# A change to a kernel

A Trainium2 kernel in Tile. Each change is traced through the code before it is run; then its result is given, and at the end why.

## The inputs

From the reference program:

~~~python
D_MODEL = 1024
BATCH = 1
SEQ = 512
DEPTH = 2
N_MIXERS = 2
EPS = 1e-6
NEG_INF = -1e30
HG_HEADS = 8
HG_DK = 128
HG_DV = D_MODEL // HG_HEADS
HG_CHUNK = 64
NSA_HEADS = 16
NSA_KV = 4
NSA_GROUP = NSA_HEADS // NSA_KV
NSA_HD = D_MODEL // NSA_HEADS
CMP_LEN = 32
CMP_STRIDE = 16
SEL_LEN = 64
SEL_TOPK = 16
WINDOW = 512
Q_BLOCK = 32
FORCED_SCORE = 1e4
D_FF = 2816
CONV_W = 3
DEPTH_2 = 1
FFN_RES_WEIGHT = 0.5
CONV_DIM = D_MODEL
CONV_K = 3
GLA_HEADS = 4
GLA_DK = D_MODEL // 2 // GLA_HEADS
GLA_DV = D_MODEL // GLA_HEADS
GLA_QK = GLA_HEADS * GLA_DK
GLA_V = GLA_HEADS * GLA_DV
GATE_RANK = 16
GATE_TAU = 16.0
CHUNK = 64
IN_SIZES = (CONV_DIM, CONV_DIM, CONV_DIM, GLA_QK, GLA_QK, GLA_V, GATE_RANK, GLA_V, D_MODEL, D_MODEL)
IN_COLS = sum(IN_SIZES)
SPLIT_POINTS = tuple(int(s) for s in np.cumsum(IN_SIZES)[:-1])
_drawn_inputs = setup_inputs
def setup_inputs(seed=0):
    out = dict(first_inputs(seed))
    for name, value in second_inputs(seed + 1).items():
        if name != "x":
            out[name + "_2"] = value
    return out
def setup_inputs(seed=0):
    import zlib
    import numpy as np
    out = dict(_drawn_inputs(seed))
    spreads = {}
    factors = {'norm_mix': 4.277,
     'norm_ffn': 4.864,
     'hg_gnorm': 8.0,
     'nsa_cmp_pe': 4.323,
     'ffn_conv_b': 7.454,
     'norm_ffn1_g_2': 5.104,
     'norm_mix_g_2': 2.9,
     'gate_b_2': 4.664,
     'gla_norm_g_2': 96.659,
     'norm_ffn2_g_2': 36.008,
     'final_norm_g_2': 20.286}
    for name, (base, spread) in spreads.items():
        noise = np.random.default_rng([zlib.crc32(name.encode()), seed]).standard_normal(out[name].shape)
        drawn = base * np.exp(spread * noise) if base else spread * noise
        out[name] = __import__('jax').numpy.asarray(drawn.astype(out[name].dtype))
    for name, factor in factors.items():
        out[name] = (out[name] * factor).astype(out[name].dtype)
    return out
~~~

## The kernel

This version passes the check below. Parts that the changes do not touch are left out, as marked.

~~~python
import heapq
from contextlib import ExitStack
import numpy as np
import concourse.bacc as bacc
import concourse.bass as bass
import concourse.tile as tile
from concourse import mybir
from concourse.bass_utils import run_bass_kernel_spmd
from concourse.masks import make_identity
F32 = mybir.dt.float32
F32R = mybir.dt.float32r
I32 = mybir.dt.int32
AF = mybir.ActivationFunctionType
OP = mybir.AluOpType
AX = mybir.AxisListType
D = 1024
S = 512
KT = 8
DFF = 2816
FT = 22
EPS = 1e-6
HALVES = ((0, 256), (256, 512))
FULL = ((0, 512),)
# ... lines 24 to 26 left out
MARKS = None
class Task:
    def __init__(self, gen):
        self.gen = gen
        self.done = False
class Weave:
    def __init__(self):
        self.t = 0.0
        self.q = []
        self.n = 0
        self.busy = False
    def spawn(self, gen, delay=0.0):
        task = Task(gen)
        self.n += 1
        heapq.heappush(self.q, (self.t + delay, self.n, task))
        return task
    def _run(self, task):
        self.busy = True
        blocked = False
        try:
            dt = next(task.gen)
            blocked = dt is None
            self.n += 1
            heapq.heappush(self.q, (self.t + (0.3 if blocked else dt), self.n, task))
        except StopIteration:
            task.done = True
        self.busy = False
        return blocked
    def pe(self, c):
        self.t += c
        if not self.busy:
            while self.q and self.q[0][0] <= self.t:
                self._run(heapq.heappop(self.q)[2])
    def wait(self, task):
        assert not self.busy
        while not task.done:
            i = next(i for i, e in enumerate(self.q) if e[2] is task)
            self.q[i] = self.q[-1]
            self.q.pop()
            heapq.heapify(self.q)
            if self._run(task):
                i = min((e for e in self.q if e[2] is not task), key=lambda e: (e[0], e[1]))
                self.q.remove(i)
                heapq.heapify(self.q)
                self._run(i[2])
    def wait_in(self, task):
        while not task.done:
            yield None
class Builder:
    def __init__(self, tc, I, out, ctx):
        self.tc = tc
        self.nc = tc.nc
        self.I = I
        self.out = out
        self.wv = Weave()
        self.sb = ctx.enter_context(tc.tile_pool(name="sb", bufs=1))
        self.ps = ctx.enter_context(tc.tile_pool(name="ps", bufs=1, space=bass.MemoryType.PSUM))
        ctx.enter_context(tc.manual_schedule())
        self.nm = 0
    def mark(self, name):
        if MARKS is not None:
            n = self.nc.get_next_instruction_name()
            MARKS.append((int("".join(c for c in str(n) if c.isdigit())), name))
    def t(self, shape, tag, bufs=1, dt=F32):
        self.nm += 1
        return self.sb.tile(shape, dt, name=f"{tag}_{self.nm}", tag=tag, bufs=bufs)
    def big(self, tag, dt=F32):
        return self.t([128, 8, 512], tag, 1, dt)
    def w2(self, dt=F32):
        return self.t([128, 512], "w2", W2_BUFS, dt)
    def pg(self, shape=None):
        self.nm += 1
        return self.ps.tile(shape or [128, 512], F32, name=f"pg_{self.nm}", tag="g", bufs=4)
    def pa(self, i, shape=None):
        self.nm += 1
        return self.ps.tile(shape or [128, 512], F32, name=f"pa{i}_{self.nm}", tag=f"a{i}", bufs=1)
    def w_init(self, blocks):
        self.wb = blocks
        self.w_dma_i = self.w_split_i = self.w_use_i = self.w_done_i = 0
        self.w_raw = {}
        self.w_hl = {}
        self.w_task = {}
        self.w_hold = False
        self.w_held = []
    def w_dma(self):
        i = self.w_dma_i
        if i >= len(self.wb):
            return
        self.w_dma_i += 1
        ap, r0, nk, c0, ncol = self.wb[i]
        raw = self.t([128, nk, ncol], "raw", RAW_BUFS)
        src = ap[r0 * 128:(r0 + nk) * 128, c0:c0 + ncol].rearrange("(k p) m -> p k m", p=128)
        self.nc.sync.dma_start(raw, src)
        self.w_raw[i] = raw
# ... lines 121 to 127 left out
        raw = self.w_raw.pop(i)
# ... lines 129 to 140 left out
    def w_start(self):
        self.w_dma()
        self.w_dma()
        for i in range(HL_BUFS):
            self.w_task[i] = self.wv.spawn(self.w_split(i))
    def w_get(self, want):
        i = self.w_use_i
        assert self.wb[i][1:] == want[1:] and str(self.wb[i][0]) == str(want[0]), (self.wb[i], want)
        self.w_use_i += 1
        self.wv.wait(self.w_task.pop(i))
        return self.w_hl.pop(i)
    def w_done(self, delay=0.7):
        i = self.w_done_i + HL_BUFS
        self.w_done_i += 1
        if i < len(self.wb):
            if self.w_hold:
                self.w_held.append(i)
            else:
                self.w_task[i] = self.wv.spawn(self.w_split(i), delay)
    def w_release(self, n=None):
        self.w_hold = n is not None
        for i in self.w_held[:n]:
            self.w_task[i] = self.wv.spawn(self.w_split(i), 0.7)
        self.w_held = self.w_held[n:] if n else []
    def mm3(self, o, wh, wl, xh, xl, first, last):
        mm = self.nc.tensor.matmul
        mm(o, wh, xh, start=first, stop=False)
        mm(o, wh, xl, start=False, stop=False)
        mm(o, wl, xh, start=False, stop=last)
# ... lines 170 to 222 left out
    def split(self, h, l, src, engine="act"):
        if engine == "act":
            self.nc.scalar.activation(h, src, AF.Copy)
        else:
            self.nc.vector.tensor_copy(h, src)
        self.nc.vector.tensor_tensor(l, src, h.bitcast(F32), op=OP.subtract)
    def norm_new(self, double=None):
        self.n_double = double
        self.n_acc = [[self.w2() for _ in range(KT - NPE + 1)] for _ in range(1 if double is None else 2)]
    def norm_add(self, k, lo, hi):
        nc = self.nc
        for i, acc in enumerate(self.n_acc):
            sc = 1.0 if i == 0 else self.n_double[:, k:k + 1]
            x = self.x[:, k, lo:hi]
            if k == 0 or k >= NPE:
                sq = acc[0 if k == 0 else k - NPE + 1]
                nc.scalar.activation(sq[:, lo:hi], x, AF.Square, scale=sc)
            else:
                sq = self.w2()
                nc.scalar.activation(sq[:, lo:hi], x, AF.Square, scale=sc)
                nc.gpsimd.tensor_tensor(acc[0][:, lo:hi], acc[0][:, lo:hi], sq[:, lo:hi], op=OP.add)
    def norm_sum(self, lo, hi, ps, accs):
        mm = self.nc.tensor.matmul
        for j in range(lo // 128, hi // 128):
            c = slice(j * 128, j * 128 + 128)
            for i, acc in enumerate(accs):
                mm(ps[:, c], acc[:, c], self.ones, start=i == 0, stop=i == len(accs) - 1)
                self.wv.pe(0.22)
    def rstd(self, ps, lo, hi):
        nc = self.nc
        a, b = lo // 128, hi // 128
        r = self.t([128, 4], "rstd", 6)
        sums = ps.rearrange("p (j m) -> p j m", m=128)[:, a:b, 0]
        nc.scalar.activation(r[:, a:b], sums, AF.Sqrt, bias=self.eps, scale=1.0 / D)
        nc.vector.reciprocal(r[:, a:b], r[:, a:b])
        return r
    def bcast(self, ps, r, lo, hi):
        for j in range(lo // 128, hi // 128):
            self.nc.tensor.matmul(ps[:, j * 128:j * 128 + 128], r[:, j:j + 1].to_broadcast([128, 128]),
                                  self.ident, start=True, stop=True)
            self.wv.pe(0.22)
# ... lines 264 to 291 left out
        ps = self.pa(0)
# ... lines 293 to 323 left out
    def norm_tiles(self, tags):
        return self.big(tags[0], F32R), self.big(tags[1], F32R)
    def consts(self):
        nc = self.nc
        self.ident = self.t([128, 128], "ident")
        make_identity(nc, self.ident)
        self.ones = self.t([128, 128], "ones")
        nc.vector.memset(self.ones, 1.0)
        self.eps = self.t([128, 1], "eps")
        nc.vector.memset(self.eps, EPS)
    def params(self):
        I, nc = self.I, self.nc
# ... lines 336 to 365 left out
    def P(self, name, off=0, n=8):
        c = self.pcol[name] + off
        return self.PT[:, c:c + n]
# ... lines 369 to 384 left out
    def ada_cols(self, layer, j, acc, pai):
        nc = self.nc
        p = self.pa(pai, [128, 4, 128])
        for i in range(4):
            nc.tensor.transpose(p[:, i, :], acc[:, i * 128:i * 128 + 128], self.ident)
            self.wv.pe(0.11)
        c = layer * 48 + j * 4
        nc.vector.tensor_reduce(self.mod[:, c:c + 4], p, AX.X, OP.add)
        nc.vector.tensor_tensor(self.mod[:, c:c + 4], self.mod[:, c:c + 4], self.P("ada_b", c, 4), op=OP.add)
    def ada_mac(self, acc, w, k, first):
        nc = self.nc
        if first:
            nc.vector.tensor_scalar(acc, w, self.cact[:, k:k + 1], None, op0=OP.mult)
        else:
            nc.vector.scalar_tensor_tensor(acc, w, self.cact[:, k:k + 1], acc, op0=OP.mult, op1=OP.add)
    def ada_first_load(self):
        self.ada0 = []
        src = self.I["ada_w"][0].rearrange("(k p) m -> p k m", p=128)
        for i, j in enumerate((2, 3, 0, 1)):
            w = self.big(f"b{i}")
            for k in (0, 4):
                self.nc.sync.dma_start(w[:, k:k + 4], src[:, k:k + 4, j * 512:j * 512 + 512])
            self.ada0.append((j, w))
    def ada_first(self):
        self.mod = self.t([128, 96], "mod")
        for i, (j, w) in enumerate(self.ada0):
            acc = self.w2()
            for k in range(KT):
                self.ada_mac(acc, w[:, k, :], k, k == 0)
            self.ada_cols(0, j, acc, i % 2)
# ... lines 415 to 417 left out
        tiles = []
        def load():
            if todo:
                j, k = todo.pop(0)
                w = self.w2()
                self.nc.scalar.dma_start(w, src[:, k, j * 512:j * 512 + 512])
                tiles.append(w)
# ... lines 425 to 436 left out
    def m(self, layer, which, k=None):
        c = layer * 48 + which * 8
        return self.mod[:, c:c + 8]
    def gs(self, name, layer, which):
        t = self.t([128, 8], "gs", 3)
        self.nc.vector.scalar_tensor_tensor(t, self.m(layer, which), 1.0, self.P(name, layer * 8),
                                            op0=OP.add, op1=OP.mult)
        return t
    def resid(self, first_mt, scale, norm):
        nc = self.nc
        def ev(m, p, lo, hi):
            mt = first_mt + m
            x = self.x[:, mt, lo:hi]
            sc = scale if isinstance(scale, float) else scale[:, mt:mt + 1]
            if scale == 1.0 and isinstance(scale, float):
                nc.vector.tensor_tensor(x, p[:, :hi - lo], x, op=OP.add)
            else:
                nc.vector.scalar_tensor_tensor(x, p[:, :hi - lo], sc, x, op0=OP.mult, op1=OP.add)
            if norm:
                self.norm_add(mt, lo, hi)
# ... lines 457 to 467 left out
        def ev(m, p, lo, hi):
            base(m, p, lo, hi)
            if m == 1:
                after_half(lo, hi)
        jobs[-1] = (b, ev)
        self.fm(X, jobs, halves=True, last_delay=W_DELAY)
    def norm_to(self, gs, sh=None, double=None, tags=("hTh", "hTl")):
        st = {}
        def begin():
            self.norm_new(double)
            st["X"], after, st["tasks"] = self.next_norm(gs, sh, tags)
            return after
        return begin, st
    def next_norm(self, gs, sh=None, tags=("hTh", "hTl")):
        X = self.norm_tiles(tags)
        tasks = []
        def after(lo, hi):
            prev = tasks[-1] if tasks else None
            tasks.append(self.wv.spawn(self.norm_half(X, lo, hi, gs, sh, prev)))
        return X, after, tasks
# ... lines 488 to 508 left out
    def hg_core(self, pair, v, o, B, done, gated, gain):
# ... lines 510 to 518 left out
        def scores(s, a, m):
            p = self.pa(a, [128, 4, 128])
            for c in range(4):
                cc = slice(c * 128, c * 128 + 128)
                mm(p[:, c, :], s["k"][:, cc], s["q"][:, cc], start=True, stop=True)
                self.wv.pe(0.22)
            nc.vector.copy_predicated(ch(s["sc"]), self.hg_mask[m], p)
# ... lines 526 to 535 left out
        while m < 128:
# ... lines 537 to 539 left out
            for a, s in enumerate(st):
                nb = 512 // (2 * m)
                T = s["T"].rearrange("p (b h) -> p b h", h=2)
# ... lines 543 to 556 left out
        for a, s in enumerate(st):
# ... lines 558 to 570 left out
            S_ = self.w2().rearrange("p (c d) -> p c d", d=128)
# ... lines 572 to 610 left out
    def hgrn(self, X, waits):
# ... lines 612 to 616 left out
        B = [self.big("b2"), self.big("b3")]
        def ev_v(i):
            def ev(t, p):
                nc.scalar.activation(v[:, t, i * 256:i * 256 + 256], p[:, :256], AF.Copy)
            return ev
        done, gated = set(), set()
        gain = self.P("hg_gnorm", 0, 1)
        tasks = []
        sl = lambda i: B[i // 8][:, i % 8, :]
        def pair_qf(pair, first=False):
            if pair >= 2:
                self.wv.wait(tasks[pair - 2])
            base = (pair % 2) * 6
            def ev_q(m, p, lo, hi):
                nc.scalar.activation(sl(base + m * 3)[:, lo:hi], p[:, :hi - lo], AF.Copy)
            def ev_f(m, p, lo, hi):
                h = pair * 2 + m
                f, k = sl(base + m * 3 + 2)[:, lo:hi], sl(base + m * 3 + 1)[:, lo:hi]
                nc.scalar.activation(f, p[:, :hi - lo], AF.Sigmoid)
                nc.scalar.activation(k, p[:, :hi - lo], AF.Sigmoid, scale=-1.0)
                nc.vector.tensor_scalar(f, f, self.lb1[:, h:h + 1], self.lb[:, h:h + 1], op0=OP.mult, op1=OP.add)
                nc.vector.tensor_scalar(k, k, self.lb1[:, h:h + 1], None, op0=OP.mult)
# ... lines 639 to 641 left out
            def core():
                if prev is not None:
                    yield from self.wv.wait_in(prev)
                yield from self.hg_core(pair, v, o, B, done, gated, gain)
            tasks.append(self.wv.spawn(core(), 1.0))
        self.hg_v = False
        pair_qf(0, True)
# ... lines 649 to 657 left out
        def ev_g(i):
            def ev(m, p, lo, hi):
                h = i * 2 + m
                if h in done:
                    s_ = self.w2()
                    nc.scalar.activation(s_, p, AF.Silu)
                    nc.vector.scalar_tensor_tensor(o[:, h, :], o[:, h, :], gain, s_, op0=OP.mult, op1=OP.mult)
                else:
                    gated.add(h)
                    nc.scalar.activation(o[:, h, :], p, AF.Silu)
            return ev
# ... lines 669 to 677 left out
    ROUNDS = ((0, 6), (6, 14), (14, 22))
    def ffn_blocks(self, up, down):
        out = []
        for a, b in self.ROUNDS:
            for t in range(a, b, 2):
                out += [(up, 0, 8, t * 128, 256), (up, 0, 8, DFF + t * 128, 256)]
            out += [(down, a, b - a, i * 256, 256) for i in range(4)]
        return out
    def ffn(self, X, waits, up, down, scale, after, conv=None):
# ... lines 687 to 689 left out
        for r, (a, b) in enumerate(self.ROUNDS):
            self.mark('  up%d' % r)
            mh, ml = self.big("b0", F32R), self.big("b1", F32R)
            for t in range(a, b, 2):
                act = {}
                edge = {}
                def ev_a(m, p, lo, hi):
# ... lines 697 to 706 left out
                    c = act[m, 1]
                    w = lambda j: cw[:, j * FT + f:j * FT + f + 1]
                    nc.scalar.activation(c[:, lo:hi], p[:, :n], AF.Identity, scale=w(2), bias=cb[:, f:f + 1])
                    for j, d in ((1, 1), (0, 2)):
                        nc.vector.scalar_tensor_tensor(c[:, lo + d:hi], p[:, :n - d], w(j), c[:, lo + d:hi],
                                                       op0=OP.mult, op1=OP.add)
                    if lo:
# ... lines 714 to 716 left out
                        nc.vector.scalar_tensor_tensor(c[:, lo:lo + 1], e[:, 1:2], w(1), c[:, lo:lo + 1],
                                                       op0=OP.mult, op1=OP.add)
                    elif hi < S:
                        edge[m] = self.t([128, 2], "edge", 2)
                        nc.vector.tensor_copy(edge[m], p[:, n - 2:n])
                    nc.scalar.activation(s_[:, lo:hi], c[:, lo:hi], AF.Silu)
                def ev_v(m, p, lo, hi):
                    s_ = act[m, 0]
                    f = t - a + m
                    nc.vector.tensor_tensor(s_[:, lo:hi], s_[:, lo:hi], p[:, :hi - lo], op=OP.mult)
                    self.split(mh[:, f, lo:hi], ml[:, f, lo:hi], s_[:, lo:hi])
# ... lines 728 to 735 left out
    NSA_COLS = (1792, 2304, 2560, 1024, 1280, 1536, 2048, 0, 256, 512, 768)
    def nsa_tables(self):
        nc = self.nc
        self.E = self.w2()
        nc.gpsimd.iota(self.E, pattern=[[-1, 512]], base=384, channel_multiplier=1,
                       allow_small_or_imprecise_dtypes=True)
        nc.gpsimd.affine_select(self.E, self.E, pattern=[[-1, 512]], compare_op=OP.is_ge, fill=1e33,
                                base=384, channel_multiplier=1)
        self.Ec = self.t([128, 4, 32], "Ec")
        nc.gpsimd.iota(self.Ec, pattern=[[128, 4], [-16, 32]], base=0, channel_multiplier=1,
                       allow_small_or_imprecise_dtypes=True)
        nc.vector.tensor_scalar(self.Ec, self.Ec, -15.5, None, op0=OP.add)
        nc.gpsimd.affine_select(self.Ec, self.Ec, pattern=[[128, 4], [-16, 32]], compare_op=OP.is_ge,
                                fill=1e33, base=-31, channel_multiplier=1)
        self.hm = self.t([128, 4], "hm")
# ... lines 751 to 754 left out
        nc.vector.memset(self.tm0, 1.0)
        nc.gpsimd.affine_select(self.tm0, self.tm0, pattern=[[0, 1]], compare_op=OP.is_ge, fill=0.0,
                                base=-31, channel_multiplier=1)
        self.zero = self.t([128, 1], "zero")
        nc.vector.memset(self.zero, 0.0)
        I = self.I
        self.cw1, self.cw2, self.cpe = [], [], []
        small = self.w2()
        for c in range(2):
# ... lines 764 to 773 left out
            pp = self.pa(c)
            nc.tensor.transpose(pp[:64, :32], pe, self.ident[:32, :32])
            pt = self.t([128, 32], f"cpe_{c}")
            nc.vector.tensor_copy(pt[0:64], pp[:64, :32])
            nc.scalar.activation(pt[64:128], pp[:64, :32], AF.Copy)
            self.cw1.append(w1)
            self.cw2.append(w2)
            self.cpe.append(pt)
    def nsa_compress(self, U, kcp, vcr):
        nc, mm = self.nc, self.nc.tensor.matmul
        for c in range(2):
            p = self.pa(0)
# ... lines 786 to 801 left out
            if c == 0:
                mm(p2[:64, :128], self.cw2[0], hid, start=True, stop=True)
                self.wv.pe(0.22)
                nc.scalar.activation(kcp[0:64], p2[:64, :128], AF.Copy)
                nc.scalar.activation(kcp[64:128], p2[:64, :128], AF.Copy)
            else:
                for g in range(4):
                    mm(p2[:, g * 64:g * 64 + 64], hid[:64, g * 128:g * 128 + 128], self.cw2[1], start=True, stop=True)
                    self.wv.pe(0.43)
                pv = p2[:, :256].rearrange("p (g d) -> p g d", g=4)
                nc.scalar.activation(vcr[:, :, 0:64], pv, AF.Copy)
                nc.vector.tensor_tensor(vcr[:, :, 64:128], pv, vcr[:, :, 0:64].bitcast(F32), op=OP.subtract)
    def nsa(self, X, waits):
        nc, mm, wv = self.nc, self.nc.tensor.matmul, self.wv
        w = self.I["nsa_w_in"][0]
        blk = lambda c: (w, 0, 8, c, 48 if c == 2560 else 256)
        slope = [2.0 ** (-8.0 * (h + 1) / 16) for h in range(16)]
        V = self.t([128, 2, 4, 4, 128], "b0", 1, F32R)
        K = self.t([128, 2, 4, 512], "b1", 1, F32R)
        Q = self.big("b2")
        U = self.t([128, 2, 4, 512], "b3")
# ... lines 823 to 825 left out
        def ev_v(br):
            def ev(t, p):
                pv = p[:, :256].rearrange("p (g d) -> p g d", g=4)
                nc.scalar.activation(V[:, br, t, :, 0:64], pv, AF.Copy)
                nc.vector.tensor_tensor(V[:, br, t, :, 64:128], pv, V[:, br, t, :, 0:64].bitcast(F32),
                                        op=OP.subtract)
            return ev
        def ev_gate(m, p, lo, hi):
            gf = self.w2()
            nc.scalar.activation(gf[:48], p[:48], AF.Sigmoid)
            pt = self.pa(0)
            for t in range(4):
                nc.tensor.transpose(pt[:, t * 48:t * 48 + 48], gf[:48, t * 128:t * 128 + 128], self.ident[:48, :48])
                wv.pe(0.11)
            nc.vector.tensor_copy(gt.rearrange("p t c -> p (t c)"), pt[:, :192])
            g0 = gt[:, 0].rearrange("p (h c) -> p h c", c=3)[:, :, 0]
            nc.vector.tensor_scalar(g0, g0, self.tm0, None, op0=OP.mult)
        def ev_c(c):
            def ev(m, p, lo, hi):
                pv = p.rearrange("p (n l) -> p n l", l=16)
                for e in range(2):
                    r = slice(e * 64, e * 64 + 64)
                    g = m * 2 + e
                    uv = U[:, c, g].rearrange("p (n l) -> p n l", l=16)
                    pe = self.cpe[c][r]
                    nc.vector.tensor_tensor(uv[0:64], pv[r], pe[:, None, 0:16].to_broadcast([64, 32, 16]), op=OP.add)
                    nc.vector.tensor_tensor(uv[64:128, 0:31], pv[r, 1:32],
                                            pe[:, None, 16:32].to_broadcast([64, 31, 16]), op=OP.add)
            return ev
        def ev_k(br):
            def ev(m, p, lo, hi):
                e0, e1 = m * 2, m * 2 + 1
                tmp = self.w2(F32R)
                nc.scalar.activation(K[0:64, br, e0], p[0:64], AF.Copy)
                nc.vector.tensor_tensor(K[64:128, br, e0], p[0:64], K[0:64, br, e0].bitcast(F32), op=OP.subtract)
                nc.scalar.activation(tmp[64:128], p[64:128], AF.Copy)
                nc.vector.tensor_tensor(K[64:128, br, e1], p[64:128], tmp[64:128].bitcast(F32), op=OP.subtract)
                nc.vector.tensor_copy(K[0:64, br, e1], tmp[64:128])
            return ev
        nc.gpsimd.memset(U[64:128, :, :, 496:512], 0.0)
        self.tm(X, [(blk(1792), ev_v(0)), (blk(2304), ev_v(1))], halves=True, waits=waits)
        self.fm(X, [(blk(2560), ev_gate)])
        self.fm(X, [(blk(1024), ev_c(0))])
        self.fm(X, [(blk(1280), ev_c(1))])
        comp = wv.spawn(self.nsa_compress(U, kcp, vcr), 1.5)
        self.fm(X, [(blk(1536), ev_k(0))])
        self.fm(X, [(blk(2048), ev_k(1))])
        cmpT = {}
        def cmp_probs(g):
            bias = self.w2()
            bv = bias.rearrange("p (t h n) -> p t h n", t=4, h=4)
            for i in range(4):
                nc.gpsimd.tensor_scalar(bv[:, :, i], self.Ec, slope[g * 4 + i], 0.0, op0=OP.mult, op1=OP.add)
            z = self.w2()
            z3 = z.rearrange("p (a n) -> p a n", n=32)
            zv = z.rearrange("p (t h n) -> p t h n", t=4, h=4)
            for e in range(2):
                p = self.pa(e)
                r = slice(e * 64, e * 64 + 64)
                pv_ = p[:, :256].rearrange("p (t h n) -> p t h n", t=4, h=2)
                for t in range(4):
                    for i in range(2):
                        mm(pv_[:, t, i], Q[r, g * 2 + i, t * 128:t * 128 + 128], kcp[r, g * 32:g * 32 + 32],
                           start=True, stop=True)
                        wv.pe(0.06)
                nc.vector.tensor_tensor(zv[:, :, e::2], pv_, bv[:, :, e::2], op=OP.add)
            mn = self.t([128, 16], "cst", 4)
            nc.vector.tensor_reduce(mn, z3, AX.X, OP.min)
            yield 1.0
            nc.vector.tensor_tensor(z3, z3, mn[:, :, None].to_broadcast([128, 16, 32]), op=OP.subtract)
            nc.scalar.activation(z, z, AF.Exp, scale=-1.0)
            yield 1.5
            se = self.t([128, 16], "cst", 4)
            nc.vector.tensor_reduce(se, z3, AX.X, OP.add)
            nc.vector.reciprocal(se, se)
            gv = gt.rearrange("p t (h c) -> p t h c", c=3)[:, :, g * 4:g * 4 + 4, 0]
            sv = se.rearrange("p (t h) -> p t h", t=4)
            nc.vector.tensor_tensor(sv, sv, gv, op=OP.mult)
            yield 0.5
            nc.vector.tensor_tensor(z3, z3, se[:, :, None].to_broadcast([128, 16, 32]), op=OP.mult)
            yield 1.0
            p = self.pa(1)
            for t in range(4):
                nc.tensor.transpose(p[:, t * 128:t * 128 + 128], z[:, t * 128:t * 128 + 128], self.ident)
                wv.pe(0.11)
            cmpT[g] = self.w2()
            nc.scalar.activation(cmpT[g], p, AF.Copy)
        qA, qB, qslots = {}, {}, []
        def pack(h):
            A, B_ = qslots[h % 6]
            r = slice((h % 2) * 64, (h % 2) * 64 + 64)
            o = slice(64 - (h % 2) * 64, 128 - (h % 2) * 64)
            src = Q[r, h // 2, :]
            nc.scalar.activation(A[r], src, AF.Copy)
            nc.gpsimd.tensor_copy(A[o], A[r])
            nc.vector.tensor_tensor(B_[r], src, A[r].bitcast(F32), op=OP.subtract)
            nc.gpsimd.tensor_copy(B_[o], B_[r])
            qA[h], qB[h] = A, B_
        NTc = self.t([128, 2, 512], "hmask")
        def bias_of(h):
            nc.gpsimd.tensor_scalar(NTc[:, h % 2, :], self.E, slope[h], 0.0, op0=OP.mult, op1=OP.add)
        def packs():
            for h in range(4):
                pack(h)
                if h < 2:
                    bias_of(h)
                yield 1.5
        units = [(h, br) for h in range(16) for br in range(2)]
        n_units = len(units)
        scr, P_, stat, po = [], {}, {}, {}
        def qk(u):
            h, br = units[u]
            g = h // 4
            mn = self.t([128, 4], "mn", 3)
            se = self.t([128, 4], "se", 3)
            zs = scr[u % 3]
            p01 = None
            for t in range(4):
                n = t * 128 + 128
                np_ = max(n, 256)
                if t == 0:
                    p01 = self.pg()
                    p = p01[:, 0:256]
                elif t == 1:
                    p = p01[:, 256:512]
                else:
                    p = self.pg()
                tk = slice(t * 128, t * 128 + 128)
                mm(p[:, :np_], qA[h][:, tk], K[:, br, g, :np_], start=True, stop=False)
                mm(p[:, :np_], qB[h][:, tk], K[:, br, g, :np_], start=False, stop=True)
                wv.pe(np_ * 0.00085)
                z = zs[t]
                nc.vector.tensor_tensor_reduce(z, p[:, :n], NTc[:, h % 2, 384 - 128 * t:512], 1.0, 3e38,
                                               op0=OP.add, op1=OP.min, accum_out=mn[:, t:t + 1])
                nc.scalar.activation(z, z, AF.Exp, scale=-1.0, bias=mn[:, t:t + 1], accum_out=se[:, t:t + 1])
            stat[u] = se
        def scale(u):
            h, br = units[u]
            se = stat.pop(u)
            f = self.t([128, 4], "pf", 3)
            nc.vector.reciprocal(f, se)
            nc.vector.tensor_tensor(f, f, gt[:, :, h * 3 + 1 + br], op=OP.mult)
            for t in range(4):
                z = scr[u % 3][t]
                nc.gpsimd.tensor_scalar(z, z, f[:, t:t + 1], self.zero, op0=OP.mult, op1=OP.add)
        PTA, PTB = [], []
        def tr(u):
            pa = scr[u % 3]
            b = u % 2
            pA = self.pa(0, [128, 2, 256])
            for t in range(2):
                for j in range(t + 1):
                    nc.tensor.transpose(pA[:, j, t * 128:t * 128 + 128], pa[t][:, j * 128:j * 128 + 128], self.ident)
                    wv.pe(0.11)
            h_, l_ = PTA[b]
            for (j, c) in ((0, slice(0, 256)), (1, slice(128, 256))):
                nc.scalar.activation(h_[:, j, c], pA[:, j, c], AF.Copy)
                nc.vector.tensor_tensor(l_[:, j, c], pA[:, j, c], h_[:, j, c].bitcast(F32), op=OP.subtract)
            h_, l_ = PTB[b]
            for jj in range(2):
                pB = self.pa(1 + jj, [128, 2, 256])
                for j in (jj * 2, jj * 2 + 1):
                    for t in range(2 if j < 3 else 1):
                        tt = 2 + t if j < 3 else 3
                        nc.tensor.transpose(pB[:, j % 2, (tt - 2) * 128:(tt - 2) * 128 + 128],
                                            pa[tt][:, j * 128:j * 128 + 128], self.ident)
                        wv.pe(0.11)
                if jj == 0:
                    nc.scalar.activation(h_[:, 0:2], pB, AF.Copy)
                    nc.vector.tensor_tensor(l_[:, 0:2], pB, h_[:, 0:2].bitcast(F32), op=OP.subtract)
                else:
                    for (j, c) in ((2, slice(0, 256)), (3, slice(128, 256))):
                        nc.scalar.activation(h_[:, j, c], pB[:, j - 2, c], AF.Copy)
                        nc.vector.tensor_tensor(l_[:, j, c], pB[:, j - 2, c], h_[:, j, c].bitcast(F32),
                                                op=OP.subtract)
        cmpP, cmpV = {}, {}
        def cmp_split(g):
            ph, pl = self.w2(F32R), self.w2(F32R)
            self.split(ph, pl, cmpT.pop(g))
            vp = self.t([128, 4, 128], "w2", W2_BUFS, F32R)
            nc.gpsimd.tensor_tensor(vp, vcr[:, g, None, :].to_broadcast([128, 4, 128]).bitcast(F32),
                                    self.hm[:, :, None].to_broadcast([128, 4, 128]), op=OP.mult)
            cmpP[g], cmpV[g] = (ph, pl), vp
        def pv(u):
            h, br = units[u]
            g, b = h // 4, u % 2
            if br == 0:
                po[h] = self.pa(3) if h % 2 == 0 else self.pg()
            p = po[h]
            for X_, lo, nj in ((PTA[b], 0, 2), (PTB[b], 256, 4)):
                for j in range(nj):
                    vv = V[:, br, j, g, :]
                    for i in range(2):
                        mm(p[:, lo:lo + 256], vv, X_[i][:, j, :], start=br == 0 and lo == 0 and j == 0 and i == 0,
                           stop=False)
                    wv.pe(0.22)
            if br == 1:
                ph, pl = cmpP[g]
                vv = cmpV[g][:, h % 4, :]
                mm(p, vv, ph, start=False, stop=False)
                mm(p, vv, pl, start=False, stop=True)
                wv.pe(0.43)
                r = slice((h % 2) * 64, (h % 2) * 64 + 64)
                tmp = self.w2()
                nc.scalar.activation(tmp[64:128], p[0:64], AF.Copy)
                nc.vector.tensor_tensor(Q[r, h // 2, :], tmp[64:128], p[64:128], op=OP.add)
                del po[h]
        def ev_q(i):
            def ev(m, p, lo, hi):
                nc.scalar.activation(Q[:, i * 2 + m, :], p, AF.Copy, scale=-0.125)
                if i == 3 and m == 0:
                    qk(0)
            return ev
        side = []
        for i in range(4):
            self.w_hold = i >= 2
            if i == 3:
                for task in side:
                    wv.wait(task)
                for tag in ("wh", "wl"):
                    scr.append(self.t([128, 2048], tag, HL_BUFS))
                cuts = ((0, 128), (128, 384), (384, 768), (768, 1280))
                a, b = scr
                scr[:] = [[a[:, x:y] for x, y in cuts], [b[:, x:y] for x, y in cuts],
                          [a[:, 1280 + x:1280 + y] for x, y in cuts[:3]] + [b[:, 1280:1792]]]
            self.fm(X, [(blk(i * 256), ev_q(i))])
            if i == 1:
                wv.wait(comp)
                b3 = self.big("b3", F32R)
                qslots += [(b3[:, j * 2, :], b3[:, j * 2 + 1, :]) for j in range(4)]
                side.append(wv.spawn(packs(), 0.5))
                side.append(wv.spawn(cmp_probs(0), 0.5))
                side.append(wv.spawn(cmp_probs(1), 4.0))
            elif i > 1:
                side.append(wv.spawn(cmp_probs(i), 0.5))
        self.w_release(1)
        self.mark('nsa-att')
        ra, rb = self.big("hTh", F32R), self.big("hTl", F32R)
        for b in range(2):
            PTB.append([ra[:, (b * 2 + i) * 2:(b * 2 + i) * 2 + 2, :].rearrange("p a (j t) -> p (a j) t", j=2)
                        for i in range(2)])
            PTA.append([rb[:, b * 2 + i, :].rearrange("p (j t) -> p j t", j=2) for i in range(2)])
            for i in range(2):
                nc.gpsimd.memset(PTA[b][i][:, 1, 0:128].bitcast(F32), 0.0)
                nc.gpsimd.memset(PTB[b][i][:, 3, 0:128].bitcast(F32), 0.0)
        qslots += [(rb[:, 4 + j * 2, :], rb[:, 5 + j * 2, :]) for j in range(2)]
        scale(0)
        qk(1)
        tr(0)
        scale(1)
        qk(2)
        wv.wait(side[-1])
        cmp_split(0)
        for u in range(n_units):
            h, br = units[u]
            if u + 2 < n_units:
                scale(u + 2)
            if u + 3 < n_units:
                if br == 0 and h + 2 < 16:
                    bias_of(h + 2)
                qk(u + 3)
            pv(u)
            if h % 4 == 0 and br == 0 and h:
                cmp_split(h // 4)
            if u + 1 < n_units:
                tr(u + 1)
            if br == 0 and h + 4 < 16:
                pack(h + 4)
        self.w_release()
# ... lines 1095 to 1098 left out
    HY = dict(cb=0, cc=1024, cu=2048, q=3072, k=3584, v=4096, lr=5120, r=5136, ga=6160, gb=7184)
    def hy_blocks(self):
        I = self.I
        w = I["w_in_2"][0]
        sec = lambda n, c=256: (w, 0, 8, n, c)
        H = self.HY
        out = [sec(H["v"] + i * 256) for i in range(4)]
# ... lines 1106 to 1118 left out
    def gla_consts(self):
        nc = self.nc
        self.gcont = self.t([128, 1024], "hmask")
        f = self.w2()[:, :128]
        nc.gpsimd.memset(f, 1.0)
        nc.gpsimd.affine_select(f, f, pattern=[[1, 128]], compare_op=OP.is_ge, fill=0.0, base=0,
                                channel_multiplier=-1)
        nc.gpsimd.memset(f[0:64, 64:128], 0.0)
        self.gm = []
        for i in range(2):
            m = self.gcont[:, 768 + i * 128:896 + i * 128].bitcast(I32)
            if i == 1:
                nc.gpsimd.memset(f, 0.0)
                nc.gpsimd.memset(f[0:64, 64:128], 1.0)
            nc.vector.tensor_copy(m, f)
            self.gm.append(m[:, None, :].to_broadcast([128, 4, 128]))
        self.one = self.t([128, 1], "one")
        nc.vector.memset(self.one, 1.0)
# ... lines 1137 to 1141 left out
    def gla_core(self, h, q, k, glr, v, o):
        nc, mm, wv = self.nc, self.nc.tensor.matmul, self.wv
        c8 = lambda ap: ap.rearrange("p (c t) -> p c t", t=64)
        c4 = lambda ap: ap.rearrange("p (c t) -> p c t", t=128)
        p = self.pa(0)
        mm(p, self.gwu[:16, h * 128:h * 128 + 128], glr[:16], start=True, stop=True)
# ... lines 1148 to 1158 left out
        E1, E2 = z, self.w2()
        nc.vector.tensor_tensor(c8(E2), c8(b), c8(b)[:, :, 31:32].to_broadcast([128, 8, 64]), op=OP.subtract)
        nc.scalar.activation(E1, E2, AF.Exp)
        nc.scalar.activation(E2, E2, AF.Exp, scale=-1.0)
# ... lines 1163 to 1168 left out
        nc.vector.tensor_copy(bl, c8(b)[:, :, 63])
        nc.vector.tensor_tensor(c8(b), bl[:, :, None].to_broadcast([128, 8, 64]), c8(b), op=OP.subtract)
        nc.scalar.activation(b, b, AF.Exp)
        dec = self.t([128, 8], "dec", 2)
# ... lines 1173 to 1176 left out
        sc = eb
        nc.gpsimd.memset(sc, 0.0)
        for i, (ks, qs) in enumerate(((E2, E1), (k, q))):
            p = self.pa(i, [128, 4, 128])
            for c in range(4):
                cc = slice(c * 128, c * 128 + 128)
                mm(p[:, c, :], ks[:, cc], qs[:, cc], start=True, stop=True)
                wv.pe(0.22)
# ... lines 1185 to 1194 left out
        for c in range(3):
            nc.tensor.transpose(pt[:, c * 128:c * 128 + 128], k[:, c * 128:c * 128 + 128], self.ident)
            wv.pe(0.11)
        kt = E2
        nc.scalar.activation(kt[:, :384], pt[:, :384], AF.Copy)
        yield 1.0
        St = self.gcont[:, :768].rearrange("p (c d) -> p c d", d=256)
        for c in range(3):
            if c == 0:
                pk = self.pa(1)
            elif c == 2:
                pk = self.pa(0)
            pp = pk[:, (c % 2) * 256:(c % 2) * 256 + 256]
# ... lines 1208 to 1215 left out
        for dv in range(2):
            po = self.pa(2 + dv)
            vc = slice(h * 256 + dv * 128, h * 256 + dv * 128 + 128)
            for c in range(4):
                cc = slice(c * 128, c * 128 + 128)
                mm(po[:, cc], v[:, c, vc], sc[:, cc], start=True, stop=c == 0)
                wv.pe(0.22)
                if c:
                    mm(po[:, cc], St[:, c - 1, dv * 128:dv * 128 + 128], q[:, cc], start=False, stop=True)
                    wv.pe(0.22)
            nc.scalar.activation(o[:, h * 2 + dv, :], po, AF.Copy)
            nc.scalar.activation(sqs[dv], po, AF.Square)
        yield 1.5
        pr = self.pa(1)
        for j in range(4):
            cc = slice(j * 128, j * 128 + 128)
            mm(pr[:, cc], sqs[0][:, cc], self.ones, start=True, stop=False)
            mm(pr[:, cc], sqs[1][:, cc], self.ones, start=False, stop=True)
# ... lines 1234 to 1245 left out
    def hybrid(self, X, waits, after):
        nc, mm, wv = self.nc, self.nc.tensor.matmul, self.wv
        H = self.HY
        w = self.I["w_in_2"][0]
        blk = lambda c, n=256: (w, 0, 8, c, n)
        v = self.t([128, 4, 1024], "b0")
        o = self.big("b1")
        qk = self.big("b2")
        R = self.big("b3")
        def ev_v(i):
            def ev(t, p):
                nc.scalar.activation(v[:, t, i * 256:i * 256 + 256], p[:, :256], AF.Copy)
            return ev
        self.tm(X, [(blk(H["v"] + i * 256), ev_v(i)) for i in range(2)], halves=True, waits=waits)
# ... lines 1260 to 1262 left out
        def ev_lr(m, p, lo, hi):
            nc.scalar.activation(glr[:16], p[:16], AF.Copy)
        self.fm(X, [(blk(H["lr"], 16), ev_lr)])
        def ev_cp(slot, sc):
            def ev(m, p, lo, hi):
                nc.scalar.activation(qk[:, slot + m, :], p, AF.Copy, scale=sc)
            return ev
        for i in range(2):
            self.fm(X, [(blk(H["q"] + i * 256), ev_cp(i * 2, 128 ** -0.5))])
            self.fm(X, [(blk(H["k"] + i * 256), ev_cp(4 + i * 2, 1.0))])
        def cores():
            for h in range(4):
                yield from self.gla_core(h, qk[:, h, :], qk[:, 4 + h, :], glr, v, o)
        self.mark('hy-r')
        core = wv.spawn(cores(), 1.0)
        def ev_r(i):
            def ev(m, p, lo, hi):
                nc.scalar.activation(R[:, i * 2 + m, :], p, AF.Silu)
            return ev
# ... lines 1282 to 1284 left out
        G = o
        for k in range(KT):
            nc.gpsimd.tensor_tensor(G[:, k, :], G[:, k, :], R[:, k, :], op=OP.mult)
        self.mark('hy-conv')
        ch, cl = self.big("b0", F32R), self.big("b2", F32R)
        cw = lambda j, f: self.P("conv_w_2", j * 8 + f, 1)
        for i in range(4):
            u = {}
            def ev_cc(m, p, lo, hi):
                u[m] = self.w2()
                nc.scalar.activation(u[m], p, AF.Copy)
            def ev_cu(m, p, lo, hi):
                f = i * 2 + m
                nc.vector.tensor_tensor(u[m], u[m], p, op=OP.mult)
                y = self.w2()
                nc.scalar.activation(y, u[m], AF.Copy, scale=cw(2, f))
                for j, d in ((1, 1), (0, 2)):
                    nc.vector.scalar_tensor_tensor(y[:, d:], u[m][:, :S - d], cw(j, f), y[:, d:],
                                                   op0=OP.mult, op1=OP.add)
                u[m] = y
            def ev_cb(m, p, lo, hi):
                f = i * 2 + m
                nc.vector.tensor_tensor(u[m], u[m], p, op=OP.mult)
                self.split(ch[:, f, :], cl[:, f, :], u[m])
# ... lines 1309 to 1313 left out
            def ev_ga(m, p, lo, hi):
                nc.scalar.activation(M1[:, i * 2 + m, :], p, AF.Sigmoid)
            def ev_c(m, p, lo, hi):
                f = i * 2 + m
                nc.vector.tensor_tensor(M1[:, f, :], M1[:, f, :], p, op=OP.mult)
# ... lines 1319 to 1321 left out
        SB = self.big("b0")
        for i in range(4):
            def ev_gb(m, p, lo, hi):
                nc.scalar.activation(SB[:, i * 2 + m, :], p, AF.Sigmoid)
# ... lines 1326 to 1332 left out
            def ev_g(m, p, lo, hi):
                f = i * 2 + m
                t = self.w2()
                nc.vector.tensor_tensor(t, SB[:, f, :], p, op=OP.mult)
                nc.vector.tensor_tensor(t, t, M1[:, f, :], op=OP.add)
                self.split(mh[:, f, :], ml[:, f, :], t)
# ... lines 1339 to 1344 left out
        ps = self.pa(0)
# ... lines 1346 to 1363 left out
    def blocks(self):
        I = self.I
# ... lines 1366 to 1382 left out
    def conv_ffn(self, X, waits, layer, after):
        I = self.I
        cw = self.P("ffn_conv_w", layer * 66, 66)
        cb = self.P("ffn_conv_b", layer * 22, 22)
        self.ffn(X, waits, I["ffn_w_up"][layer], I["ffn_w_down"][layer], self.m(layer, 5), after, (cw, cb))
    def load_x(self):
        nc = self.nc
        xt = self.t([128, 4, 1024], "hTh")
        src = self.I["x"][0].rearrange("(j p) d -> p j d", p=128)
        nc.sync.dma_start(xt, src)
        self.x = self.big("x")
        self.norm_new()
        return xt
    def x_in(self, xt):
        nc = self.nc
        for k in range(KT):
            p = self.pg([128, 4, 128])
            for j in range(4):
                nc.tensor.transpose(p[:, j, :], xt[:, j, k * 128:k * 128 + 128], self.ident)
            nc.vector.tensor_copy(self.x[:, k, :], p.rearrange("p j t -> p (j t)"))
            self.norm_add(k, 0, 512)
    def dump(self):
        nc = self.nc
        ot = self.t([128, 4, 1024], "hTl")
        for k in range(KT):
            p = self.pg([128, 4, 128])
            for j in range(4):
                nc.tensor.transpose(p[:, j, :], self.x[:, k, j * 128:j * 128 + 128], self.ident)
            nc.vector.tensor_copy(ot[:, :, k * 128:k * 128 + 128], p)
        nc.sync.dma_start(self.out[0].rearrange("(j p) d -> p j d", p=128), ot)
    def build(self, stop=99):
        nc, wv = self.nc, self.wv
# ... lines 1415 to 1425 left out
        X, after, tasks = self.next_norm(self.gs("norm_mix", 0, 1), self.m(0, 0))
# ... lines 1427 to 1440 left out
        def begin1():
            wv.wait(t1)
            b1, self.st1 = self.norm_to(self.gs("norm_mix", 1, 1), self.m(1, 0))
            return b1()
# ... lines 1445 to 1453 left out
        I = self.I
        def begin2():
            gg = self.t([128, 8], "gs", 3)
            nc.vector.tensor_tensor(gg, self.P("final_norm"), self.P("norm_ffn1_g_2"), op=OP.mult)
            b2, self.st2 = self.norm_to(gg, double=self.P("final_norm"))
            return b2()
# ... lines 1460 to 1478 left out
        def begin_out():
            self.norm_new()
            ot = self.t([128, 4, 1024], "hTh")
            def after(lo, hi):
                tasks.append(wv.spawn(self.final_half(lo, hi, ot)))
            return after
# ... lines 1485 to 1487 left out
def build(tc, I, out, stop=99):
    with ExitStack() as ctx:
        Builder(tc, I, out, ctx).build(stop)
def kernel(**inputs):
    arrays = {n: np.ascontiguousarray(np.asarray(a)) for n, a in inputs.items()}
    nc = bacc.Bacc("TRN2", target_bir_lowering=False, num_devices=1)
    I = {}
    feed = {}
    for n, a in arrays.items():
        I[n] = nc.dram_tensor(f"in_{n}_dram", a.shape, mybir.dt.from_np(a.dtype), kind="ExternalInput").ap()
        feed[f"in_{n}_dram"] = a
    out = nc.dram_tensor("out_0_dram", arrays["x"].shape, F32, kind="ExternalOutput").ap()
# ... lines 1500 to 1504 left out
~~~

## The check

Each version is built for the chip and then run in the instruction-level simulator with its race detector on. The run must end, and the outputs must be finite and agree with the reference within bounds. A version can fail by a data race, a semaphore race, a deadlock, NaN or inf, wrong values, a read of memory that it has not written, or a refusal by the build. The simulator fills memory that was never written with NaN and refuses most reads of bytes that still belong to an earlier tile. Tile gives a tile its slot at its first write; tiles of one tag take their slots in the order in which the code first writes them, while other ready work may be reordered; a deadlock over slots is found when the kernel is built.

## Change 1, to the kernel above

~~~diff
--- before.py
+++ after.py
@@ -879,8 +879,9 @@
             z = self.w2()
             z3 = z.rearrange("p (a n) -> p a n", n=32)
             zv = z.rearrange("p (t h n) -> p t h n", t=4, h=4)
+            bank = self.pa if g < 3 else lambda i: self.pa(3)
             for e in range(2):
-                p = self.pa(e)
+                p = bank(e)
                 r = slice(e * 64, e * 64 + 64)
                 pv_ = p[:, :256].rearrange("p (t h n) -> p t h n", t=4, h=2)
                 for t in range(4):
@@ -904,7 +905,7 @@
             yield 0.5
             nc.vector.tensor_tensor(z3, z3, se[:, :, None].to_broadcast([128, 16, 32]), op=OP.mult)
             yield 1.0
-            p = self.pa(1)
+            p = bank(1)
             for t in range(4):
                 nc.tensor.transpose(p[:, t * 128:t * 128 + 128], z[:, t * 128:t * 128 + 128], self.ident)
                 wv.pe(0.11)
@@ -917,9 +918,9 @@
             o = slice(64 - (h % 2) * 64, 128 - (h % 2) * 64)
             src = Q[r, h // 2, :]
             nc.scalar.activation(A[r], src, AF.Copy)
-            nc.gpsimd.tensor_copy(A[o], A[r])
+            nc.gpsimd.tensor_scalar(A[o], A[r].bitcast(F32), 1.0, 0.0, op0=OP.mult, op1=OP.add)
             nc.vector.tensor_tensor(B_[r], src, A[r].bitcast(F32), op=OP.subtract)
-            nc.gpsimd.tensor_copy(B_[o], B_[r])
+            nc.gpsimd.tensor_scalar(B_[o], B_[r].bitcast(F32), 1.0, 0.0, op0=OP.mult, op1=OP.add)
             qA[h], qB[h] = A, B_
         NTc = self.t([128, 2, 512], "hmask")
         def bias_of(h):
@@ -939,23 +940,22 @@
             mn = self.t([128, 4], "mn", 3)
             se = self.t([128, 4], "se", 3)
             zs = scr[u % 3]
-            p01 = None
+            ps = []
             for t in range(4):
-                n = t * 128 + 128
-                np_ = max(n, 256)
-                if t == 0:
-                    p01 = self.pg()
-                    p = p01[:, 0:256]
-                elif t == 1:
-                    p = p01[:, 256:512]
+                np_ = max(t * 128 + 128, 256)
+                if t == 1:
+                    p = ps[0][:, 256:512]
                 else:
                     p = self.pg()
+                ps.append(p)
                 tk = slice(t * 128, t * 128 + 128)
                 mm(p[:, :np_], qA[h][:, tk], K[:, br, g, :np_], start=True, stop=False)
                 mm(p[:, :np_], qB[h][:, tk], K[:, br, g, :np_], start=False, stop=True)
                 wv.pe(np_ * 0.00085)
+            for t in range(4):
+                n = t * 128 + 128
                 z = zs[t]
-                nc.vector.tensor_tensor_reduce(z, p[:, :n], NTc[:, h % 2, 384 - 128 * t:512], 1.0, 3e38,
+                nc.vector.tensor_tensor_reduce(z, ps[t][:, :n], NTc[:, h % 2, 384 - 128 * t:512], 1.0, 3e38,
                                                op0=OP.add, op1=OP.min, accum_out=mn[:, t:t + 1])
                 nc.scalar.activation(z, z, AF.Exp, scale=-1.0, bias=mn[:, t:t + 1], accum_out=se[:, t:t + 1])
             stat[u] = se
@@ -972,32 +972,20 @@
         def tr(u):
             pa = scr[u % 3]
             b = u % 2
-            pA = self.pa(0, [128, 2, 256])
+            pA, pB = ptr[0], ptr[1:]
             for t in range(2):
                 for j in range(t + 1):
                     nc.tensor.transpose(pA[:, j, t * 128:t * 128 + 128], pa[t][:, j * 128:j * 128 + 128], self.ident)
                     wv.pe(0.11)
-            h_, l_ = PTA[b]
-            for (j, c) in ((0, slice(0, 256)), (1, slice(128, 256))):
-                nc.scalar.activation(h_[:, j, c], pA[:, j, c], AF.Copy)
-                nc.vector.tensor_tensor(l_[:, j, c], pA[:, j, c], h_[:, j, c].bitcast(F32), op=OP.subtract)
-            h_, l_ = PTB[b]
-            for jj in range(2):
-                pB = self.pa(1 + jj, [128, 2, 256])
-                for j in (jj * 2, jj * 2 + 1):
-                    for t in range(2 if j < 3 else 1):
-                        tt = 2 + t if j < 3 else 3
-                        nc.tensor.transpose(pB[:, j % 2, (tt - 2) * 128:(tt - 2) * 128 + 128],
-                                            pa[tt][:, j * 128:j * 128 + 128], self.ident)
-                        wv.pe(0.11)
-                if jj == 0:
-                    nc.scalar.activation(h_[:, 0:2], pB, AF.Copy)
-                    nc.vector.tensor_tensor(l_[:, 0:2], pB, h_[:, 0:2].bitcast(F32), op=OP.subtract)
-                else:
-                    for (j, c) in ((2, slice(0, 256)), (3, slice(128, 256))):
-                        nc.scalar.activation(h_[:, j, c], pB[:, j - 2, c], AF.Copy)
-                        nc.vector.tensor_tensor(l_[:, j, c], pB[:, j - 2, c], h_[:, j, c].bitcast(F32),
-                                                op=OP.subtract)
+            for j in range(4):
+                for t in range(2 if j < 3 else 1):
+                    tt = 2 + t if j < 3 else 3
+                    nc.tensor.transpose(pB[j // 2][:, j % 2, (tt - 2) * 128:(tt - 2) * 128 + 128],
+                                        pa[tt][:, j * 128:j * 128 + 128], self.ident)
+                    wv.pe(0.11)
+            for p, (h_, l_), j in ((pA, PTA[b], 0), (pB[0], PTB[b], 0), (pB[1], PTB[b], 2)):
+                nc.scalar.activation(h_[:, j:j + 2], p, AF.Copy)
+                nc.vector.tensor_tensor(l_[:, j:j + 2], p, h_[:, j:j + 2].bitcast(F32), op=OP.subtract)
         cmpP, cmpV = {}, {}
         def cmp_split(g):
             ph, pl = self.w2(F32R), self.w2(F32R)
@@ -1065,9 +1053,9 @@
             PTB.append([ra[:, (b * 2 + i) * 2:(b * 2 + i) * 2 + 2, :].rearrange("p a (j t) -> p (a j) t", j=2)
                         for i in range(2)])
             PTA.append([rb[:, b * 2 + i, :].rearrange("p (j t) -> p j t", j=2) for i in range(2)])
-            for i in range(2):
-                nc.gpsimd.memset(PTA[b][i][:, 1, 0:128].bitcast(F32), 0.0)
-                nc.gpsimd.memset(PTB[b][i][:, 3, 0:128].bitcast(F32), 0.0)
+        ptr = [self.pa(i, [128, 2, 256]) for i in range(3)]
+        for i in (0, 2):
+            nc.vector.memset(ptr[i][:, 1, 0:128], 0.0)
         qslots += [(rb[:, 4 + j * 2, :], rb[:, 5 + j * 2, :]) for j in range(2)]
         scale(0)
         qk(1)
~~~

### Trace

1. The diff, hunk by hunk.
- H1, `cmp_probs`: `bank` keeps tags a0/a1 for g < 3 and uses tag a3 for every PSUM tile of g = 3.
- H2: the transpose tile of `cmp_probs` becomes `bank(1)`.
- H3, `pack`: two GpSimd `tensor_copy` become `tensor_scalar` (x*1+0), input bitcast to F32, output F32R, partitions r to o.
- H4, `qk`: all eight matmuls come first, then the four reduce/Exp pairs; tag "g" (4 slots).
- H5, `tr`: uses three persistent tiles `ptr` (tags a0, a1, a2); evacuates whole `[128, 2, 256]` tiles after all transposes.
- H6: the GpSimd memsets of `PTA`/`PTB` go; `ptr` is allocated and VectorE zeroes `ptr[0][:, 1, 0:128]` and `ptr[2][:, 1, 0:128]`.

2. H1/H2, slot a3 (bufs=1). `cmp_probs(3)` is spawned after the i = 3 `fm`, delay 0.5. It first runs inside a later `wv.pe`, in `qk(1)` or `tr(0)`, or at `wv.wait(side[-1])`. Its three a3 tiles: e=0 (matmuls, then `tensor_tensor(zv[:, :, 0::2], pv_, ...)`), e=1 (same), then the transpose tile read by `activation(cmpT[g], p)`. Each tile is read in code before the next is written, so the slot passes on in order. Can `po[h] = self.pa(3)` overlap? It is first taken in `pv(0)`, after `wv.wait(side[-1])`, and `side[-1]` is `cmp_probs(3)`. That wait separates them.

3. Does anything else want a0, a1 or a2 while `ptr` lives? `comp` is waited at i = 1. At i = 3 `for task in side: wv.wait(task)` finishes `packs`, `cmp_probs(0)`, `(1)` and `(2)` (spawned at i = 2). `cmp_probs(3)` now avoids a0/a1. In the unit loop the PSUM requests are `pg()` and `pa(3)` only. `w_release(1)` spawns `w_split`, whose body is left out. The `ptr` slots are released after `tr(31)`, which is the last reader.

4. H4, tag "g" count. Old `qk` took three tiles (t = 0, 2, 3) and so does the new one; now all three are live together. Odd h holds `po[h] = self.pg()` from `pv(h,0)` to `pv(h,1)`.
- u=2 (h=1, br=0): `qk(5)` takes 3, its reads are issued, `pv(2)` takes po[1]: at most 4.
- u=3: `qk(6)` takes 3 while po[1] is open: 1 + 3 = 4. The slots come from the tiles of `qk(5)`, whose readers precede in VectorE order. `pv(3)` closes po[1].
- u=31: no `qk`; po[15] closes.
The limit of 4 is met exactly; slots come from a free pool, so the open po does not block the third request.

5. `qk(0)` runs in `ev_q` at i = 3, m = 0, inside `fm`, whose body is left out. If `fm` holds one `pg` tile, and that tile's read `activation(Q...)` is issued just before `qk(0)`, the count is at most 4. The number of allocations inside the callback is three both before and after; only the overlap of their lives rises.

6. H4, bank shared by t=0 and t=1. Group t=0 writes `ps[0][:, :256]` (start, then stop). Group t=1 writes `ps[0][:, 256:512]` with `start=True`. The Trainium skill, "PSUM — Partial Sum Buffer", states that the first-matmul flag clears the written-bits of the whole bank but leaves data readable. Group t=0 is complete by then, and matmuls complete in program order. The read `ps[0][:, :128]` therefore sees the finished sum. `ps[1][:, :256]` is the slice at columns 256:512. t=2 reads 384 columns, t=3 reads 512, all written (`np_` 384, 512). `n` is recomputed in the second loop.

7. Does moving the reads change `NTc` or `scr` use? `bias_of(h+2)` writes slot h % 2 before `qk(u+3)`; at u=0 `qk(3)` is h=1 and reads slot 1, while slot 0 was last read by `qk(1)`, already issued. The whole of `qk` stays at the same code position, so these orders hold. `cmp_probs(3)` interleaving in `wv.pe` takes tiles only of a3, w2 and "cst".

8. H5/H6, who writes each byte of `ptr`.
- pA: t=0, j=0 → [0, 0:128]; t=1, j=0 → [0, 128:256]; t=1, j=1 → [1, 128:256]. Region [1, 0:128] comes from the memset.
- pB[0]: j=0, 1 with tt=2, 3 → all 512 columns.
- pB[1]: j=2 → [0, 0:256]; j=3, tt=3 → [1, 128:256]; [1, 0:128] from `memset(ptr[2]...)`.
Every byte read is written under the `ptr` name before `tr(0)`. `ptr[1]` gets its slot at its first transpose.

9. Do the zeros survive 32 trips? No transpose addresses [1, 0:128]. Clearing bits leaves data, by step 6. Each fp32 transpose overwrites its own region on each trip, as a transpose on a fresh tile with unknown bits has to. The memset is VectorE, fp32, into PSUM: a 4-byte write by an engine with a PSUM port. The zero region then gives h_ = 0 and l_ = 0 − 0 = 0.

10. Removed memsets. `PTA[b][i]` is `[128, 2, 256]`; `h_[:, 0:2]` covers all of it. `PTB[b][i]` is `[128, 4, 256]`; j=0 and j=2 slices cover 0:4. `tr(0)` fills b=0 before `pv(0)`, `tr(1)` (in trip u=0) fills b=1 before `pv(1)`. Nothing unwritten remains for `pv`. Shapes of out and in agree at `[128, 2, 256]`.

11. Hazards on persistent `ptr`. `tr(u+1)` transposes after the ScalarE and VectorE reads of `tr(u)`: a write-after-read on one tile, which Tile tracks. ScalarE read and VectorE read of one bank: the VectorE op reads `h_`, written by that ScalarE op, so it waits for it. The subtraction has one PSUM input, which is the allowed count. The memset against the first transpose in the same bank: two engines within one tensor, serialised by Tile's bank tracking.

12. H3. h even: r = 0:64, o = 64:128; `A[o] = A[r]*1 + 0`. x*1+0 in fp32 is exact, and `A[r]` already holds F32R-rounded values, so rounding on write changes nothing. Operands are SBUF only, legal for GpSimd. Is the partition shift legal for `tensor_scalar`? The Trainium skill, "SBUF — State Buffer", takes each operand's partitions from its own dim 0 with one channel count: 64 and 64 here. On a GpSimd `tensor_scalar` with an F32R output, the Trainium skill does not say; the GpSimd `tensor_tensor` into F32R `vp` with a bitcast input shows the engine writing that dtype. The two neighbours on GpSimd touch different tiles, A and B_, each waiting on its own producer.

13. Weighing. No certain fault was found. The possible ones, in order: a build refusal of the GpSimd `tensor_scalar` in step 12, a slot deadlock on "g" at exactly 4 in steps 4 and 5. The riskiest new access is the whole-tile read of `ptr[0]` and `ptr[2]`, closed by `nc.vector.memset(ptr[i][:, 1, 0:128], 0.0)`; the a0/a1 conflict is closed by `bank`. The forecast is a pass.

Verdict before the run: it passes the check (chance of passing: 77 in 100).

### Result

The version passed the check.

## Why change 1 passed

A near version deadlocked:

~~~text
DeadlockException: Deadlock detected!
Tile raw_998_7736 (needed by I-7737, InstDMACopy from kernel.py::119) is waiting for a slot of tag 'raw' of pool 'sb' (bufs=2); all of that tag's slots are held by raw_921_7259, raw_941_7406.
Tile pa0_973_7582 (needed by I-7583, InstMatmult from kernel.py::888) is waiting for a slot of tag 'a0' of pool 'ps' (bufs=1); all of that tag's slots are held by pa0_963_7554.
If the tiles on a line above must be live at the same time, raise bufs= for their tag or give some of them another tag.
  line 1487, in kernel: with tile.TileContext(nc) as tc:
~~~

From that version to this one:

~~~diff
--- before.py
+++ after.py
@@ -880,6 +880,7 @@
             z3 = z.rearrange("p (a n) -> p a n", n=32)
             zv = z.rearrange("p (t h n) -> p t h n", t=4, h=4)
+            bank = self.pa if g < 3 else lambda i: self.pa(3)
             for e in range(2):
-                p = self.pa(e)
+                p = bank(e)
                 r = slice(e * 64, e * 64 + 64)
                 pv_ = p[:, :256].rearrange("p (t h n) -> p t h n", t=4, h=2)
@@ -905,5 +906,5 @@
             nc.vector.tensor_tensor(z3, z3, se[:, :, None].to_broadcast([128, 16, 32]), op=OP.mult)
             yield 1.0
-            p = self.pa(1)
+            p = bank(1)
             for t in range(4):
                 nc.tensor.transpose(p[:, t * 128:t * 128 + 128], z[:, t * 128:t * 128 + 128], self.ident)
~~~

The change turns tags a0, a1 and a2 (each `bufs=1`) into long-lived tiles: `ptr = [self.pa(i, [128, 2, 256]) for i in range(3)]`, read until `tr(31)`. `ptr[0]` takes its slot at `nc.vector.memset(ptr[i][:, 1, 0:128], 0.0)`. `cmp_probs(3)` is spawned after the last Q block and first runs after that memset, inside a `wv.pe` or at `wv.wait(side[-1])`. The line `bank = self.pa if g < 3 else lambda i: self.pa(3)` sends its three PSUM tiles to a3, which `pv(0)` first takes after that wait. Groups 0 to 2 are waited for at i = 3, before `ptr` exists.

The rule: tiles of one tag are first written in code order, as the check says, and a one-slot tag frees only after its holder's last use. The near version kept `p = self.pa(e)`. Its message shows `pa0_973_7582`, needed by matmul I-7583 from line 888, the `mm(pv_[:, t, i], ...)` of `cmp_probs`, waiting on a0 held by `pa0_963_7554`. The `self.nm` count identifies the holder as `ptr[0]`: the three `ptr` tiles are 963 to 965, `f` of `scale(0)` is 966, `mn`, `se` and two `pg` tiles of `qk(1)` are 967 to 970, `bias` and `z` of `cmp_probs(3)` are 971 and 972, and its `self.pa(0)` is 973. That matmul stands in TensorE order before the later `tr` transposes and before `pv(25)` (h = 12, br = 1), the first to need `cmpP[3]`, which itself precedes `tr(31)`, so `ptr[0]` never frees. The second hunk avoids the same clash of `self.pa(1)` with `ptr[1]` (not run alone). The 'raw' line is likely a consequence of the stall. The build found the cycle, so no program reached a chip.

The trace in hindsight. The forecast was right. Steps 2 and 3 decided it: `bank` keeps `cmp_probs(3)` off a0/a1 while `ptr` lives, and `wv.wait(side[-1])` separates its a3 tiles from `po`. Two statements are false as worded, without effect on the forecast. Step 8 says every byte read is written before `tr(0)`; only the memset regions are, and the rest is written by the transposes inside `tr(0)`, ahead of its reads. Step 12 calls A and B_ different tiles; they are disjoint slices of one tile, `b3` or `rb`. Step 3 rested on the left-out `w_split`, step 5 on the left-out `fm`. Step 12 called the rewrite of `A[r]` exact but did not give `B_[r]` the same check, and leaned on the `vp` line for legality. The pass settles, for build and simulator only, the GpSimd `tensor_scalar` into F32R and the count of 4 on tag "g".

To carry over. When a one-slot PSUM tag becomes a tile held across a whole loop, list every other request for that tag, including those of spawned generators, and check that each is finished before the tile's first write, first written after the tile's last use, or moved to another tag (or raise `bufs=` for the tag).
